# A change to a kernel

A Trainium2 kernel in Tile for eight cores. Each change is traced through the code before it is run; then its result is given, and at the end why.

## The inputs

From the reference program:

~~~python
D_MODEL = 1024
BATCH = 1
SEQ = 512
DEPTH = 2
N_META = 16
N_A = DEPTH // 2
N_B = DEPTH - N_A
N_HEADS = 8
HEAD_DIM = D_MODEL // N_HEADS
D_FF = 2816
CONV_WIDTH = 3
BLOCK = 128
PAD = (-N_META) % BLOCK
LN_EPS = 1e-5
DEEPNORM_ALPHA = (2 * DEPTH) ** 0.25
DEEPNORM_BETA = (8 * DEPTH) ** -0.25
NEG_INF = -1e30
kernel_name = "yoco_shortconv_fox_macaron_deepnorm"
_drawn_inputs = setup_float32
def setup_float32(seed: int = 0) -> dict:
    key = jax.random.key(0)
    ks = jax.random.split(key, 20)
    f32 = jnp.float32
    def nrm(k, shape, scale):
        return jax.random.normal(k, shape, f32) * scale
    d_s = D_MODEL ** -0.5
    f_s = D_FF ** -0.5
    x = nrm(ks[0], (BATCH, SEQ, D_MODEL), 1.0)
    meta = nrm(ks[1], (N_META, D_MODEL), 1.0)
    ffn1_wg = nrm(ks[2], (DEPTH, D_MODEL, D_FF), d_s)
    ffn1_wu = nrm(ks[3], (DEPTH, D_MODEL, D_FF), d_s)
    ffn1_wd = nrm(ks[4], (DEPTH, D_FF, D_MODEL), f_s * DEEPNORM_BETA)
    ffn2_wg = nrm(ks[5], (DEPTH, D_MODEL, D_FF), d_s)
    ffn2_wu = nrm(ks[6], (DEPTH, D_MODEL, D_FF), d_s)
    ffn2_wd = nrm(ks[7], (DEPTH, D_FF, D_MODEL), f_s * DEEPNORM_BETA)
    ln_gain = 1.0 + nrm(ks[8], (DEPTH, 3, D_MODEL), 0.02)
    ln_bias = nrm(ks[9], (DEPTH, 3, D_MODEL), 0.02)
    conv_w_in = nrm(ks[10], (N_A, D_MODEL, 3 * D_MODEL), d_s)
    conv_w = nrm(ks[11], (N_A, CONV_WIDTH, D_MODEL), CONV_WIDTH ** -0.5)
    conv_w_out = nrm(ks[12], (N_A, D_MODEL, D_MODEL), d_s * DEEPNORM_BETA)
    w_k = nrm(ks[13], (D_MODEL, D_MODEL), d_s)
    w_v = nrm(ks[14], (D_MODEL, D_MODEL), d_s * DEEPNORM_BETA)
    w_f = nrm(ks[15], (D_MODEL, N_HEADS), d_s * 0.5)
    kv_w = jnp.concatenate([w_k, w_v, w_f], axis=1)
    f_bias = 3.0 + nrm(ks[16], (N_HEADS,), 0.5)
    attn_w_q = nrm(ks[17], (N_B, D_MODEL, D_MODEL), d_s)
    attn_w_o = nrm(ks[18], (N_B, D_MODEL, D_MODEL), d_s * DEEPNORM_BETA)
    return {"x": x, "meta": meta,
            "ffn1_wg": ffn1_wg, "ffn1_wu": ffn1_wu, "ffn1_wd": ffn1_wd,
            "ffn2_wg": ffn2_wg, "ffn2_wu": ffn2_wu, "ffn2_wd": ffn2_wd,
            "ln_gain": ln_gain, "ln_bias": ln_bias,
            "conv_w_in": conv_w_in, "conv_w": conv_w, "conv_w_out": conv_w_out,
            "kv_w": kv_w, "f_bias": f_bias,
            "attn_w_q": attn_w_q, "attn_w_o": attn_w_o}
def setup_float32(seed=0):
    import zlib
    import numpy as np
    out = dict(_drawn_inputs(seed))
    spreads = {}
    factors = {'meta': 10.935, 'f_bias': 26.624, 'attn_w_q': 2.986}
    for name, (base, spread) in spreads.items():
        noise = np.random.default_rng([zlib.crc32(name.encode()), seed]).standard_normal(out[name].shape)
        drawn = base * np.exp(spread * noise) if base else spread * noise
        out[name] = __import__('jax').numpy.asarray(drawn.astype(out[name].dtype))
    for name, factor in factors.items():
        out[name] = (out[name] * factor).astype(out[name].dtype)
    return out
def setup_inputs():
    return {k: jnp.asarray(v).astype(jnp.bfloat16) for k, v in setup_float32(0).items()}
~~~

## The kernel

This version passes the check below.

~~~python
from concourse import mybir
import concourse.bass as bass
from concourse.masks import make_identity, make_causal_mask
CORES = ("core_a", "core_b", "hbm")
def input_shard_spec():
    return {
        "ffn1_wg": (None, None, CORES),
        "ffn1_wu": (None, None, CORES),
        "ffn1_wd": (None, CORES, None),
        "ffn2_wg": (None, None, CORES),
        "ffn2_wu": (None, None, CORES),
        "ffn2_wd": (None, CORES, None),
        "conv_w": (None, None, CORES),
        "conv_w_out": (None, CORES, None),
        "attn_w_q": (None, None, CORES),
        "attn_w_o": (None, CORES, None),
        "f_bias": (CORES,),
    }
GROUPS = [list(range(8))]
ALPHA = 4.0 ** 0.25
EPS = 1e-5
FT = ((0, 128), (128, 128), (256, 96))
SEED = -1.8343391965361263e-20
C3, CA, CB, CC = -0.31380043, 2.525840348338506, -1.675495131029699, 2.764005295886142
DG = ((0, 3), (3, 6), (6, 8))
NCH = 4
T0 = (0, 144, 272, 400)
NS = (144, 128, 128, 128)
NT0 = (18, 16, 16, 16)
KT = [(0, 16), (16, 144), (144, 272), (272, 400), (400, 528)]
BANKS = {"mm": 5, "ln": 2, "tr": 1}
LOAD_START = 15.0
LOAD_DUTY = 0.42
WARM = 0.7
NSEMS = 88
def RS(li, c):
    return False
def PR(li, c):
    return -(li * 4 + c)
class Plan:
    COLL = (0.65, 0.35)
    def __init__(self):
        self.ops = []
        self.last_w = {}
        self.readers = {}
        self.cur = 0
    def bank(self, kind):
        return {"kind": kind, "ops": [], "tile": None}
    def op(self, eng, dur, fn, r=(), w=(), b=(), prio=None, table=None, release=0.0, kind=None):
        i = len(self.ops)
        deps = set()
        for k in r:
            deps |= self.last_w.get(k, set())
            self.readers.setdefault(k, set()).add(i)
        for k in w:
            deps |= self.last_w.get(k, set()) | self.readers.get(k, set())
            self.last_w[k] = {i}
            self.readers[k] = set()
        deps.discard(i)
        for x in b:
            x["ops"].append(i)
        engs = (eng,) if isinstance(eng, str) else eng
        self.ops.append(dict(i=i, engs=engs, dur=dur, fn=fn, deps=deps, b=b, prio=self.cur if prio is None else prio, table=table, release=release, kind=kind, w=list(w)))
        return i
    @staticmethod
    def lat(a, e, b):
        if a["kind"] == "coll":
            return Plan.COLL[1]
        if a["kind"] == "rs":
            return 2.3
        if a["kind"] == "load":
            return 1.0
        if b["kind"] == "rs":
            return 0.25
        pre = Plan.COLL[0] if b["kind"] == "coll" else 0.15
        if e == "PE":
            return 0.0 if "PE" in b["engs"] else 0.2
        return pre
    def schedule(self):
        ops = self.ops
        n = len(ops)
        succ = [[] for _ in range(n)]
        for o in ops:
            for d in o["deps"]:
                succ[d].append(o["i"])
        tail = [0.0] * n
        for o in reversed(ops):
            i = o["i"]
            tail[i] = o["dur"] + max([Plan.lat(o, o["engs"][0], ops[s]) + tail[s] for s in succ[i]], default=0.0)
        pending = [len(o["deps"]) for o in ops]
        ready = [o["release"] for o in ops]
        free = {"PE": 0.0, "DVE": 0.0, "ACT": 0.0, "POOL": 0.0, "DMA": 0.0, "NET": 0.0}
        table = None
        slots = {k: [0.0] * c for k, c in BANKS.items()}
        left = {}
        cand = set(o["i"] for o in ops if not o["deps"])
        end = [0.0] * n
        start = [0.0] * n
        placed = [None] * n
        def alloc_at(o):
            t = 0.0
            for x in o["b"]:
                if "slot" not in x:
                    f = [s for s in slots[x["kind"]] if s is not None]
                    if not f:
                        return None
                    t = max(t, min(f))
            return t
        done = 0
        while done < n:
            opts = []
            for i in cand:
                o = ops[i]
                a = alloc_at(o)
                if a is None:
                    continue
                for e in o["engs"]:
                    t = max(ready[i], free[e], a)
                    opts.append((t, e, i))
            assert opts, "no operation can run"
            t0 = min(t for t, _, _ in opts)
            best = min((x for x in opts if x[0] <= t0 + 1e-9), key=lambda x: (-ops[x[2]]["prio"], -tail[x[2]], x[2]))
            t, e, i = best
            o = ops[i]
            cand.discard(i)
            dur = o["dur"]
            if e == "ACT" and o["table"] is not None and table not in o["table"]:
                table = o["table"][0]
                dur += 1.3
            for x in o["b"]:
                if "slot" not in x:
                    s = min((s for s in range(len(slots[x["kind"]])) if slots[x["kind"]][s] is not None), key=lambda s: slots[x["kind"]][s])
                    x["slot"] = s
                    slots[x["kind"]][s] = None
                    x["left"] = len(x["ops"])
                    x["end"] = 0.0
            start[i], end[i], placed[i] = t, t + dur, e
            free[e] = t + dur
            for x in o["b"]:
                x["left"] -= 1
                x["end"] = max(x["end"], t + dur + 0.2)
                if x["left"] == 0:
                    slots[x["kind"]][x["slot"]] = x["end"]
            for s in succ[i]:
                pending[s] -= 1
                ready[s] = max(ready[s], end[i] + Plan.lat(o, e, ops[s]))
                if pending[s] == 0:
                    cand.add(s)
            done += 1
        self.start, self.end, self.placed = start, end, placed
        return sorted(range(n), key=lambda i: (start[i], i))
def kernel(tc, ins, outs):
    nc = tc.nc
    bf = mybir.dt.bfloat16
    f32 = mybir.dt.float32
    i32 = mybir.dt.int32
    A = mybir.ActivationFunctionType
    Op = mybir.AluOpType
    X = mybir.AxisListType.X
    V = nc.vector
    S = nc.scalar
    G = nc.gpsimd
    out = outs[0]
    class PE:
        last = None
        def matmul(self, *a, **k):
            self.last = nc.tensor.matmul(*a, **k)
        def transpose(self, *a, **k):
            self.last = nc.tensor.transpose(*a, **k)
    T = PE()
    SYNC = mybir.DependencyInfo(mybir.DependencyClass.Sync, mybir.DependencyReason.DATA)
    RSQ = (
        (3, 2, SEED, 2, Op.mult, Op.mult, ("r",), "r2"),
        (4, 3, SEED, 1, Op.mult, Op.mult, ("r2", "v"), "w"),
        (6, 4, CB, 4, Op.add, Op.mult, ("w",), "q"),
        (7, 4, -CA, 2, Op.add, Op.mult, ("w", "r"), "f"),
        (5, 6, CC, 7, Op.add, Op.mult, ("q", "f"), "rs"),
    )
    P = Plan()
    op = P.op
    def mmt(n, cols):
        return n * max(0.027, cols * 0.000514)
    def vt_(cols, rate=0.96):
        return 0.065 + cols / rate / 1000
    with (
        tc.tile_pool(name="w", bufs=1) as wp,
        tc.tile_pool(name="act", bufs=1) as ap,
        tc.tile_pool(name="ps", bufs=1, space=bass.MemoryType.PSUM) as pp,
    ):
        made = {}
        def at(shape, dt, name):
            if name not in made:
                made[name] = ap.tile(shape, dt, name=name)
            return made[name]
        banks = {k: [pp.tile([128, 8, 128], bf, name=f"tr{i}") if k == "tr" else pp.tile([128, 512], f32, name=f"{k}{i}") for i in range(c)]
                 for k, c in BANKS.items()}
        def B(x):
            return banks[x["kind"]][x["slot"]]
        pid = nc.sync.partition_id()
        pidg = nc.gpsimd.partition_id()
        def evac(dst, src, eng):
            if eng == "ACT":
                S.copy(dst, src)
            else:
                V.tensor_copy(dst, src)
        EV = ("ACT", "DVE")
        load_clock = [0.0]
        def load(key, us, dst, src, late=True):
            rel = 1.2
            if late:
                rel = LOAD_START + load_clock[0] / LOAD_DUTY
                load_clock[0] += us
            i = op("DMA", us, lambda e: nc.sync.dma_start(out=dst(), in_=src()), w=[key], kind="load", release=rel)
            P.ops[i]["prio"] = -100 - i / 1000
            P.ops[i]["late"] = late
        xs = wp.tile([128, 4, 1024], bf, name="xs")
        xm = wp.tile([16, 1024], bf, name="xm")
        lnp_raw = wp.tile([48, 2, 128], bf, name="lnp_raw")
        cw_raw = wp.tile([128, 3], bf, name="cw_raw")
        fb_raw = wp.tile([128, 1], bf, name="fb_raw")
        W = {}
        def load_w(name, l, cols, late=True, key=None):
            t = wp.tile([128, 8, cols], bf, name=f"{name}_{l}")
            src = lambda: ins[name][l].rearrange("(k p) f -> p k f", p=128)
            n = 2 if cols > 128 else 1
            for a in range(n):
                ks = slice(a * 8 // n, (a + 1) * 8 // n)
                load((name, l, a), cols * 8 / 1310 / n, lambda ks=ks: t[:, ks], lambda ks=ks: src()[:, ks], late)
            return t, [(name, l, a) for a in range(n)]
        def load_wd(name, l, late=True):
            t = wp.tile([128, 3, 1024], bf, name=f"{name}_{l}")
            load((name, l, 0), 1.58, lambda: t[:, 0:2], lambda: ins[name][l, 0:256].rearrange("(k p) d -> p k d", p=128), late)
            load((name, l, 1), 0.6, lambda: t[0:96, 2], lambda: ins[name][l, 256:352], late)
            return t, [(name, l, 0), (name, l, 1)]
        def load_cols(name, src, offs, tot):
            t = wp.tile([128, 8, tot], bf, name=name)
            b = 0
            for i, (o, n) in enumerate(offs):
                load((name, i), 1.46 if n > 1 else 0.45, lambda b=b, n=n: t[:, :, b:b + n],
                     lambda o=o, n=n: src.rearrange("(k p) c -> p k c", p=128)[:, :, bass.ds(pid * n + o, n)])
                b += n
            return t, [(name, i) for i in range(len(offs))]
        def load_row(name):
            t = wp.tile([128, 1024], bf, name="r_" + name)
            load((name, 0), 0.8, lambda: t[:], lambda: ins[name][0])
            return t, [(name, 0)]
        def xload(c):
            load(("xs", c), 0.78, lambda: xs[:, c], lambda: ins["x"][0, c * 128:(c + 1) * 128], False)
        load(("xm",), 0.09, lambda: xm[:], lambda: ins["meta"][:, :], False)
        xload(0)
        W["g", 0, 1] = load_w("ffn1_wg", 0, 352, False)
        xload(1)
        W["u", 0, 1] = load_w("ffn1_wu", 0, 352, False)
        load(("lnp0",), 0.07, lambda: lnp_raw[:, 0], lambda: ins["ln_gain"][:, :, :].rearrange("l s (k p) -> (l s k) p", p=128), False)
        load(("lnp1",), 0.07, lambda: lnp_raw[:, 1], lambda: ins["ln_bias"][:, :, :].rearrange("l s (k p) -> (l s k) p", p=128), False)
        xload(2)
        W["d", 0, 1] = load_wd("ffn1_wd", 0, False)
        xload(3)
        load(("cw_raw",), 0.17, lambda: cw_raw[:], lambda: ins["conv_w"][0].rearrange("j c -> c j"), False)
        load(("fb_raw",), 0.06, lambda: fb_raw[:], lambda: ins["f_bias"][None, :].to_broadcast([128, 1]), False)
        wcin, wcin_k = load_cols("wcin", ins["conv_w_in"][0], ((1024, 128), (2048, 128), (0, 128)), 384)
        wcout, wcout_k = load_row("conv_w_out")
        for s in ("g", "u"):
            W[s, 0, 2] = load_w("ffn2_w" + s, 0, 352)
        W["d", 0, 2] = load_wd("ffn2_wd", 0)
        wkv, wkv_k = load_cols("wkv", ins["kv_w"], ((0, 128), (1024, 128), (2048, 1)), 257)
        for s in ("g", "u"):
            W[s, 1, 1] = load_w("ffn1_w" + s, 1, 352)
        W["d", 1, 1] = load_wd("ffn1_wd", 1)
        wq, wq_k = load_w("attn_w_q", 0, 128)
        wo, wo_k = load_row("attn_w_o")
        for s in ("g", "u"):
            W[s, 1, 2] = load_w("ffn2_w" + s, 1, 352)
        W["d", 1, 2] = load_wd("ffn2_wd", 1)
        ident = wp.tile([128, 128], bf, name="ident")
        make_identity(nc, ident[:])
        onesd = wp.tile([128, 128], bf, name="onesd")
        V.memset(onesd[:], 1.0 / 1024)
        gexp = wp.tile([128, 2, 48, 18], bf, name="gexp")
        cdiag = wp.tile([128, 3, 128], bf, name="cdiag")
        cmask = wp.tile([128, 128], bf, name="cmask")
        utri = wp.tile([128, 128], f32, name="utri")
        onesf = wp.tile([128, 128], f32, name="onesf")
        ones3 = wp.tile([3, 128], bf, name="ones3")
        fg = wp.tile([128, 6, 5], f32, name="fg")
        pre = wp.tile([128, 6], f32, name="pre")
        fc = wp.tile([128, 5, 3], bf, name="fc")
        fb = wp.tile([128, 1], f32, name="fb")
        ubuf = wp.tile([128, 2 + 528], bf, name="ubuf")
        lng = wp.tile([128, 2, 48], bf, name="lng")
        cw = wp.tile([128, 3], f32, name="cw")
        s5 = wp.tile([1, 1], bf, name="s5")
        kT = wp.tile([128, 528], bf, name="kT")
        vt = wp.tile([128, 5, 128], bf, name="vt")
        ct = wp.tile([3, 528], bf, name="ct")
        op("ACT", 0.06, lambda e: S.activation(s5[0:1, 0:1], ident[0:1, 0:1], A.Silu), w=["s5"], table=("silu",))
        wb = P.bank("mm")
        for _ in range(7):
            op("PE", 0.43, lambda e: [T.matmul(B(wb)[:, 0:128], lhsT=onesd[:], rhs=onesd[:], start=True, stop=True) for _ in range(4)], b=[wb], release=0.8)
        def setup():
            x = P.bank("tr")
            def tr(e):
                for j in range(2):
                    T.transpose(B(x)[:, j, 0:48], lnp_raw[:, j], ident[0:48, 0:48])
            op("PE", 0.15, tr, r=[("lnp0",), ("lnp1",)], w=["lngp"], b=[x])
            op("DVE", 0.2, lambda e: V.tensor_copy(lng[:], B(x)[:, 0:2, 0:48]), r=["lngp"], w=["lng"], b=[x])
            for li in range(6):
                for j in range(2):
                    op("POOL", 0.35, lambda e, j=j, li=li: G.tensor_copy(
                        gexp[:, j, li * 8:(li + 1) * 8], lng[:, j, li * 8:(li + 1) * 8].unsqueeze(2).to_broadcast([128, 8, 18])),
                        r=["lng"], w=[("gexp", j, li)])
                if li == 0:
                    op("POOL", 0.2, lambda e: G.tensor_copy(cw[:], cw_raw[:]), r=[("cw_raw",)], w=["cw"])
                    def cd(e):
                        G.memset(ubuf[:, 0:2], 0.0)
                        for j in range(3):
                            G.tensor_scalar(out=cdiag[:, j], in0=ident[:], scalar1=cw[:, j:j + 1], scalar2=None, op0=Op.mult)
                    op("POOL", 1.0, cd, r=["cw"], w=["cdiag"])
            def rest(e):
                make_causal_mask(nc, cmask[:], -1e30)
                G.memset(onesf[:], 1.0)
                G.memset(utri[:], 1.0)
                G.affine_select(out=utri[:], in_=utri[:], compare_op=Op.is_ge, fill=0.0, base=0, pattern=[[1, 128]], channel_multiplier=-1)
                G.memset(ones3[:], 1.0)
                G.memset(fg[:, 0], 1e30)
                G.memset(pre[:, 0:1], 0.0)
                G.tensor_copy(fb[:], fb_raw[:])
            op("POOL", 4.0, rest, r=[("fb_raw",)], w=["consts"])
        def transpose_in(c, dst, parts):
            for src, key, lo, n in parts:
                x = P.bank("tr")
                def tr(e, src=src, n=n, x=x):
                    for k in range(8):
                        T.transpose(B(x)[:, k, 0:n], src[:, k * 128:(k + 1) * 128], ident[0:n, 0:n])
                op("PE", 0.53 if n > 16 else 0.22, tr, r=[key], w=[("trx", c, lo)], b=[x])
                for a in (0, 4):
                    op(EV, vt_(4 * n), lambda e, a=a, lo=lo, n=n, x=x: evac(dst[:, a:a + 4, lo:lo + n], B(x)[:, a:a + 4, 0:n], e),
                       r=[("trx", c, lo)], w=[("h", c, a, lo)], b=[x])
        class Rows:
            def __init__(self, tile, flat, keys, lo=0):
                self.tile, self.flat, self.lo, self.keys = tile, flat, lo, keys
            def rhs(self, k):
                return self.tile[:, k, self.lo:] if self.flat else self.tile[:, :, k, :]
        def mm8(x, lo, n, lhs, h, rows=128):
            def f(e):
                for k in range(8):
                    T.matmul(B(x)[0:rows, lo:lo + n], lhsT=lhs(k), rhs=h.rhs(k), start=(k == 0), stop=(k == 7))
            return f
        def down(c, li, wfn, wk, rhs, rk, ks, N, nt):
            part = at([128, 64 * NT0[c]], bf, f"part{c}")[:, 0:64 * nt].rearrange("p (s k t) -> p s k t", s=8, k=8)
            for gi, (d0, d1) in enumerate(DG):
                x = P.bank("mm")
                def mm(e, d0=d0, d1=d1, x=x):
                    for d in range(d0, d1):
                        for i, (k, kn) in enumerate(ks):
                            T.matmul(B(x)[:, (d - d0) * N:(d - d0 + 1) * N], lhsT=wfn(k, kn, d), rhs=rhs[0:kn, k], start=(i == 0), stop=(i == len(ks) - 1))
                op("PE", mmt((d1 - d0) * len(ks), N), mm, r=wk + rk, w=[("dn", c, gi)], b=[x])
                op(EV, vt_((d1 - d0) * N), lambda e, d0=d0, d1=d1, x=x: evac(
                    part[:, :, d0:d1].rearrange("p s d t -> p d s t"),
                    B(x)[:, 0:(d1 - d0) * N].rearrange("p (d s t) -> p d s t", s=8, t=nt), e),
                    r=[("dn", c, gi)], w=[("part", c, gi)], b=[x])
            return part
        def ffn(c, li, l, s, h, N, nt):
            P.cur = PR(li, c)
            (wg, wgk), (wu, wuk), (wd, wdk) = W["g", l, s], W["u", l, s], W["d", l, s]
            act = at([128, 3, N], bf, f"act{c}_{N}")
            sg = at([128, 3, N], bf, f"sg{c}_{N}")
            th = at([128, 3, N], f32, f"th{c % 2}") if l == 1 else None
            for w, wk, nm in ((wg, wgk, "g"), (wu, wuk, "u")):
                x = P.bank("mm")
                for i, (f0, fn) in enumerate(FT):
                    op("PE", mmt(8, N), mm8(x, i * N, N, lambda k, w=w, f0=f0, fn=fn: w[:, k, f0:f0 + fn], h, fn),
                       r=wk + h.keys, w=[("p" + nm, c, i)], b=[x])
                for pi, (p, a, b) in enumerate(((128, 0, 2), (96, 2, 3))):
                    cols = (b - a) * N
                    pk = [("p" + nm, c, i) for i in range(a, b)]
                    src = lambda x=x, p=p, a=a, b=b: B(x)[0:p, a * N:b * N]
                    fl = lambda t, p=p, a=a, b=b: t[0:p, a:b].rearrange("p a n -> p (a n)")
                    if nm == "u":
                        op("DVE", vt_(cols), lambda e, src=src, fl=fl: V.scalar_tensor_tensor(
                            out=fl(act), in0=fl(sg), scalar=0.5 if l == 0 else 0.25, in1=src(), op0=Op.mult, op1=Op.mult),
                            r=pk + [("sg", c, pi)], w=[("act", c, pi)], b=[x])
                    elif l == 0:
                        op("ACT", 0.06 + cols / 1200, lambda e, src=src, fl=fl: S.activation(fl(sg), src(), A.Silu),
                           r=pk, w=[("sg", c, pi)], b=[x], table=("silu",))
                    else:
                        op("ACT", 0.06 + cols / 1200, lambda e, src=src, fl=fl: S.activation(fl(th), src(), A.Tanh, scale=0.5),
                           r=pk, w=[("th", c % 2, pi)], b=[x], table=("silu", "exp"))
                        op("DVE", vt_(cols), lambda e, src=src, fl=fl: V.scalar_tensor_tensor(
                            out=fl(sg), in0=fl(th), scalar=1.0, in1=src(), op0=Op.add, op1=Op.mult),
                            r=pk + [("th", c % 2, pi)], w=[("sg", c, pi)], b=[x])
            return down(c, li, lambda k, kn, d: wd[0:kn, k, d * 128:(d + 1) * 128], wdk, act, [("act", c, 0), ("act", c, 1)],
                        [(i, fn) for i, (_, fn) in enumerate(FT)], N, nt)
        def exchange(c, nt, dst, src, r, w, tile, part=None, **pat):
            sem = sems.pop()
            rs = "reduce" in pat
            def go(e):
                inc = cc.remote_dma_broadcast_einops(dst(), src(), remote_sem=sem, **pat)
                cc.wait_inc(sem, inc, acquire=[tile[:]], acquire_for_writing=[part] if rs else [])
            if not rs:
                op("DMA", 0.82 if nt == 18 else 0.73, go, r=r, w=w, kind="coll")
                return
            told = sems.pop()
            word = FLAGS[c]
            def tell(e):
                inc = cc.remote_dma_broadcast_einops(word[:, :, :], part[:, 0, 0, 0:1], remote_sem=told, repeat="R p f -> S p R f")
                cc.wait_inc(told, inc, acquire=[word[:], part])
            op("DMA", 0.05, tell, r=r, w=[("word", c)], kind="coll")
            op("NET", 0.05, go, r=r + [("word", c)], w=w + r, kind="rs")
        def reduce_ln(c, li, part, nt, hres, hk, final=False):
            n = 8 * nt
            yy = at([128, 8, 2, nt], bf, f"yy{c}_{nt}")
            y = yy[:, :, 0]
            x = P.bank("ln")
            pk = [("part", c, g) for g in range(3)]
            if RS(li, c):
                recv = RSUM[c]
                exchange(c, nt, lambda: recv[:, 0:n], lambda: part.rearrange("p s k t -> p (s k t)"), pk, [("rsum", c)], recv, part,
                         reduce="R p (S f) -> S p f", op=Op.add)
                op("DVE", vt_(n), lambda e: V.scalar_tensor_tensor(
                    out=y, in0=hres, scalar=ALPHA, in1=recv[:, 0:n].rearrange("p (k t) -> p k t", k=8), op0=Op.mult, op1=Op.add),
                   r=[("rsum", c), hk], w=[("y", c)])
            else:
                recv = RECV[c]
                exchange(c, nt, lambda: recv[:, :, 0:n], lambda: part.rearrange("p s k t -> p s (k t)"), pk, [("recv", c)], recv,
                         rearrange="R p S f -> S p R f")
                def sm8(e):
                    for r in range(8):
                        T.matmul(B(x)[:, 0:n], lhsT=ident[:], rhs=recv[:, r, 0:n], start=(r == 0), stop=(r == 7))
                op("PE", mmt(8, n), sm8, r=[("recv", c)], w=[("sum", c)], b=[x])
                op("DVE", vt_(n), lambda e: V.scalar_tensor_tensor(
                    out=y, in0=hres, scalar=ALPHA, in1=B(x)[:, 0:n].rearrange("p (k t) -> p k t", k=8), op0=Op.mult, op1=Op.add),
                   r=[("sum", c), hk], w=[("y", c)], b=[x])
            def sq(e):
                if e == "ACT":
                    S.activation(yy[:, :, 1], y, A.Square)
                else:
                    V.tensor_tensor(out=yy[:, :, 1], in0=y, in1=y, op=Op.mult)
            op(("DVE", "ACT"), vt_(n, 1.9), sq, r=[("y", c)], w=[("y2", c)])
            st = lambda a, b: B(x)[:, 160 + a * nt:160 + b * nt]
            def stats(e):
                for k in range(8):
                    T.matmul(st(0, 2), lhsT=onesd[:], rhs=yy[:, k].rearrange("p a t -> p (a t)"), start=(k == 0), stop=(k == 7))
            op("PE", mmt(8, 2 * nt), stats, r=[("y", c), ("y2", c)], w=[("st", c)], b=[x])
            sm = at([128, 8, nt], f32, f"sm{c}_{nt}")
            bc = lambda a: a.unsqueeze(1).to_broadcast([128, 8, nt])
            z = at([128, 2, 8, nt], bf, f"z{c}_{nt}")
            gk = lambda j: gexp[:, j, li * 8:(li + 1) * 8, 0:nt]
            K = lambda *a: [("lnk", c) + (i,) for i in a]
            op("ACT", 0.07, lambda e: S.activation(sm[:, 0], st(0, 1), A.Square), r=[("st", c)], w=K("m2"), b=[x])
            op("DVE", 0.09, lambda e: V.scalar_tensor_tensor(out=sm[:, 1], in0=st(1, 2), scalar=EPS, in1=sm[:, 0], op0=Op.add, op1=Op.subtract),
               r=[("st", c)] + K("m2"), w=K("v"), b=[x])
            op("DVE", vt_(n), lambda e: V.tensor_tensor(out=z[:, 0], in0=y, in1=bc(st(0, 1)), op=Op.subtract), r=[("st", c), ("y", c)], w=K("z0"), b=[x])
            op("DVE", 0.085, lambda e: V.tensor_scalar(out=sm[:, 2].bitcast(i32), in0=sm[:, 1].bitcast(i32), scalar1=1, scalar2=-1,
                                                      op0=Op.logical_shift_right, op1=Op.bitwise_xor), r=K("v"), w=K("r"))
            op("DVE", vt_(n, 1.9), lambda e: V.tensor_tensor(out=z[:, 1], in0=z[:, 0], in1=gk(0), op=Op.mult), r=K("z0") + [("gexp", 0, li)], w=K("z1"))
            for o_, a, sc, b, p0, p1, rr, ww in RSQ:
                op("DVE", 0.09, lambda e, o_=o_, a=a, sc=sc, b=b, p0=p0, p1=p1: V.scalar_tensor_tensor(
                    out=sm[:, o_], in0=sm[:, a], scalar=sc, in1=sm[:, b], op0=p0, op1=p1), r=K(*rr), w=K(ww))
            zr = at([128, 8, nt], bf, f"zr{c}_{nt}")
            op("DVE", vt_(n), lambda e: V.scalar_tensor_tensor(out=zr[:], in0=bc(sm[:, 5]), scalar=SEED * C3, in1=z[:, 1], op0=Op.mult, op1=Op.mult),
               r=K("rs", "z1"), w=K("zr"))
            if not final:
                hs = at([128, 8, nt], bf, f"hs{c}_{li % 2}_{nt}")
                op("DVE", vt_(n, 1.9), lambda e: V.tensor_tensor(out=hs[:], in0=zr[:], in1=gk(1), op=Op.add),
                   r=K("zr") + [("gexp", 1, li)], w=[("hs", c, li % 2)])
                return hs
            o = at([128, nt, 4, 2], bf, f"of{c}")
            op("DVE", vt_(n), lambda e: V.tensor_tensor(out=o[:].rearrange("p t k j -> p (k j) t"), in0=zr[:], in1=gk(1), op=Op.add),
               r=K("zr") + [("gexp", 1, li)], w=[("o", c)])
            return o
        def gather(c, li, hs, nt, flat=False):
            if flat:
                hT = HFLAT[c]
                dst, pat = hT[:].rearrange("p k (r t) -> p k r t", r=8), "R p k t -> S p k R t"
                key = ("hF", c)
            else:
                hT = HT[c, li % 2]
                dst, pat = hT[:, :, :, 0:nt], "R p k t -> S p R k t"
                key = ("hT", c, li % 2)
            exchange(c, nt, lambda: dst, lambda: hs[:], [("hs", c, li % 2)], [key], hT, repeat=pat)
            return Rows(hT if flat or nt == NT0[c] else hT[:, :, :, 0:nt], flat, [key])
        def conv(c, li, h, N, nt):
            P.cur = PR(li, c)
            t0 = T0[c]
            sb = at([128, 2, N], bf, f"cv{c}")
            xs_ = [P.bank("mm") for _ in range(3)]
            for j in range(3):
                op("PE", mmt(8, N), mm8(xs_[j], 0, N, lambda k, j=j: wcin[:, k, j * 128:(j + 1) * 128], h), r=[wcin_k[j]] + h.keys, w=[("cp", c, j)], b=[xs_[j]])
                if j == 1:
                    op("DVE", vt_(N), lambda e: V.tensor_tensor(out=ubuf[:, 2 + t0:2 + t0 + N], in0=sb[:, 0], in1=B(xs_[1])[:, 0:N], op=Op.mult),
                       r=[("cs", c, 0), ("cp", c, 1)], w=[("ub", c)], b=[xs_[1]])
                else:
                    op(EV, vt_(N), lambda e, j=j: evac(sb[:, j // 2], B(xs_[j])[:, 0:N], e), r=[("cp", c, j)], w=[("cs", c, j // 2)], b=[xs_[j]])
            x = P.bank("mm")
            def taps(e):
                for j in range(3):
                    T.matmul(B(x)[:, 0:N], lhsT=cdiag[:, j], rhs=ubuf[:, t0 + j:t0 + j + N], start=(j == 0), stop=(j == 2))
            op("PE", mmt(3, N), taps, r=["cdiag", ("ub", c)] + ([("ub", c - 1)] if c else []), w=[("cy", c)], b=[x])
            zc = at([128, 1, N], bf, f"zc{c}")
            op("DVE", vt_(N), lambda e: V.tensor_tensor(out=zc[:, 0], in0=sb[:, 1], in1=B(x)[:, 0:N], op=Op.mult), r=[("cs", c, 1), ("cy", c)], w=[("zc", c)], b=[x])
            return down(c, li, lambda k, kn, d: wcout[:, d * 128:(d + 1) * 128], wcout_k, zc, [("zc", c)], [(0, 128)], N, nt)
        def kv(c, h, N):
            P.cur = PR(2.6, c)
            x = P.bank("mm")
            op("PE", mmt(8, N), mm8(x, 0, N, lambda k: wkv[:, k, 0:128], h), r=[wkv_k[0]] + h.keys, w=[("pk", c)], b=[x])
            op(EV, vt_(N), lambda e: evac(kT[:, T0[c]:T0[c] + N], B(x)[:, 0:N], e), r=[("pk", c)], w=[("kT", c)], b=[x])
            tiles = [(0, 0, 16), (1, 16, 144)] if c == 0 else [(c + 1, 0, 128)]
            for j, a, b in tiles:
                y = P.bank("mm")
                def mm(e, a=a, b=b, y=y):
                    for k in range(8):
                        T.matmul(B(y)[0:b - a, 0:129], lhsT=h.tile[:, k, a:b], rhs=wkv[:, k, 128:257], start=(k == 0), stop=(k == 7))
                op("PE", mmt(8, 129), mm, r=wkv_k[1:] + h.keys, w=[("pv", j)], b=[y])
                op("DVE", 0.07, lambda e, a=a, b=b, j=j, y=y: V.tensor_scalar(
                    out=fg[0:b - a, 0, j:j + 1], in0=B(y)[0:b - a, 128:129], scalar1=fb[0:b - a, 0:1], scalar2=None, op0=Op.add),
                   r=[("pv", j), "consts"], w=[("fcol", j)], b=[y])
                op(EV, vt_(128), lambda e, a=a, b=b, j=j, y=y: evac(vt[0:b - a, j], B(y)[0:b - a, 0:128], e), r=[("pv", j)], w=[("vt", j)], b=[y])
        def forget(j0, j1):
            n = j1 - j0
            t = fg[:, :, j0:j1]
            x, y = P.bank("mm"), P.bank("tr")
            F = lambda *a: [("f", i, j0) for i in a]
            op("DVE", 0.08, lambda e: V.scalar_tensor_tensor(out=t[:, 1], in0=t[:, 0], scalar=-1.0, in1=t[:, 0], op0=Op.mult, op1=Op.max),
               r=[("fcol", j) for j in range(j0, j1)], w=F(1))
            op("ACT", 0.1, lambda e: S.activation(t[:, 2], t[:, 1], A.Exp, scale=-1.0), r=F(1), w=F(2), table=("exp",))
            def y0(e):
                V.tensor_scalar(out=t[:, 3], in0=t[:, 2], scalar1=-0.306852819, scalar2=1.0, op0=Op.mult, op1=Op.add)
                V.tensor_tensor(out=t[:, 3], in0=t[:, 3], in1=t[:, 2], op=Op.mult)
            op("DVE", 0.3, y0, r=F(2), w=F(3))
            op("ACT", 0.1, lambda e: S.activation(t[:, 1], t[:, 3], A.Exp), r=F(3), w=F(1, 8), table=("exp",))
            def halley(e):
                V.scalar_tensor_tensor(out=t[:, 4], in0=t[:, 2], scalar=1.0, in1=t[:, 1], op0=Op.add, op1=Op.subtract)
                V.scalar_tensor_tensor(out=t[:, 5], in0=t[:, 2], scalar=1.0, in1=t[:, 1], op0=Op.add, op1=Op.add)
                V.reciprocal(t[:, 5], t[:, 5])
                V.scalar_tensor_tensor(out=t[:, 3], in0=t[:, 0], scalar=0.0, in1=t[:, 3], op0=Op.min, op1=Op.subtract)
                V.scalar_tensor_tensor(out=t[:, 4], in0=t[:, 4], scalar=-2.0, in1=t[:, 5], op0=Op.mult, op1=Op.mult)
                V.tensor_tensor(out=t[:, 4], in0=t[:, 4], in1=t[:, 3], op=Op.add)
            op("DVE", 1.1, halley, r=F(2, 3, 8), w=F(4))
            op("DVE", 0.08, lambda e: V.tensor_tensor_scan(out=pre[:, j0 + 1:j1 + 1], data0=onesf[:, 0:n], data1=t[:, 4], initial=pre[:, j0:j0 + 1], op0=Op.mult, op1=Op.add),
               r=F(4) + ["consts", ("pre", j0)], w=[("pre", j1)])
            def cum(e):
                T.matmul(B(x)[:, j0:j1], lhsT=utri[:], rhs=t[:, 4], start=True, stop=False)
                T.matmul(B(x)[:, j0:j1], lhsT=onesf[:], rhs=pre[:, j0:j1], start=False, stop=True)
            op("PE", 0.5, cum, r=["consts", ("pre", j1)] + F(4), w=F(5), b=[x])
            def chain(e):
                ps = B(x)[:, j0:j1]
                V.tensor_scalar(out=fc[:, j0:j1, 0], in0=ps, scalar1=-1.0, scalar2=None, op0=Op.mult)
                V.scalar_tensor_tensor(out=t[:, 5], in0=ps, scalar=-1.0, in1=fc[:, j0:j1, 0], op0=Op.mult, op1=Op.subtract)
                V.tensor_copy(fc[:, j0:j1, 1], t[:, 5])
                V.tensor_tensor(out=fc[:, j0:j1, 2], in0=t[:, 5], in1=fc[:, j0:j1, 1], op=Op.subtract)
            op("DVE", 0.8, chain, r=F(5), w=F(6), b=[x])
            def tr(e):
                for j in range(j0, j1):
                    T.transpose(B(y)[0:3, j - j0], fc[:, j], ident[:])
            op("PE", 0.07 * n, tr, r=F(6), w=F(7), b=[y])
            def out_(e):
                a = j0
                if j0 == 0:
                    V.tensor_copy(ct[:, 0:16], B(y)[0:3, 0, 0:16])
                    a = 1
                V.tensor_copy(ct[:, KT[a][0]:KT[j1 - 1][1]].rearrange("p (j t) -> p j t", t=128), B(y)[0:3, a - j0:n])
            op("DVE", vt_(128 * n) + (0.08 if j0 == 0 else 0), out_, r=F(7), w=[("ct", j) for j in range(j0, j1)], b=[y])
        def attn(c, li, h, nt):
            P.cur = PR(li, c)
            N = 128
            x = P.bank("mm")
            op("PE", mmt(8, N), mm8(x, 0, N, lambda k: wq[:, k], h), r=wq_k + h.keys, w=[("pq", c)], b=[x])
            qT = at([128, N], bf, f"qT{c}")
            op("ACT", 0.17, lambda e: S.mul(qT[:], B(x)[:, 0:N], 128.0 ** -0.5), r=[("pq", c)], w=[("qT", c)], b=[x])
            nj = c + 2
            nk = KT[nj - 1][1]
            groups = [list(range(nj))] if c < 3 else [[0, 1, 2], [3, 4]]
            sm = at([128, 8], f32, f"am{c}")
            p = at([128, 528], bf, f"p{c}")
            scs = []
            for gi, js in enumerate(groups):
                sc = P.bank("mm")
                lo, hi = KT[js[0]][0], KT[js[-1]][1]
                def score(e, sc=sc, lo=lo, hi=hi, js=js):
                    T.matmul(B(sc)[:, 0:hi - lo], lhsT=qT[:], rhs=kT[:, lo:hi], start=True, stop=False, skip_group_check=True)
                    T.matmul(B(sc)[:, 0:hi - lo], lhsT=ones3[:], rhs=ct[:, lo:hi], start=False, stop=js[-1] != nj - 1, skip_group_check=True)
                    if js[-1] == nj - 1:
                        T.matmul(B(sc)[:, hi - lo - 128:hi - lo], lhsT=ident[:], rhs=cmask[:], start=False, stop=True, skip_group_check=True)
                op("PE", mmt(1, 2 * (hi - lo)) + 0.27, score, r=[("qT", c), "consts"] + [("ct", j) for j in js] + [("kT", max(0, j - 1)) for j in js], w=[("sc", c, gi)], b=[sc])
                op("DVE", vt_(hi - lo), lambda e, sc=sc, lo=lo, hi=hi, gi=gi: V.tensor_reduce(
                    out=sm[:, gi:gi + 1], in_=B(sc)[:, 0:hi - lo], axis=X, op=Op.max, negate=True), r=[("sc", c, gi)], w=[("mx", c, gi)], b=[sc])
                scs.append((sc, lo, hi))
            two = len(groups) == 2
            mk = [("mx", c, 0)]
            if two:
                op("DVE", 0.07, lambda e: V.tensor_tensor(out=sm[:, 2:3], in0=sm[:, 0:1], in1=sm[:, 1:2], op=Op.min), r=[("mx", c, 0), ("mx", c, 1)], w=[("mx", c, 2)])
                mk = [("mx", c, 2)]
            nmax = sm[:, 2:3] if two else sm[:, 0:1]
            for gi, (sc, lo, hi) in enumerate(scs):
                op("ACT", 0.1 + (hi - lo) / 1200, lambda e, sc=sc, lo=lo, hi=hi, gi=gi: S.activation(
                    p[:, lo:hi], B(sc)[:, 0:hi - lo], A.Exp, bias=nmax, accum_out=sm[:, 3 + gi:4 + gi]), r=mk + [("sc", c, gi)], w=[("p", c, gi)], b=[sc], table=("exp",))
            pk = [("p", c, gi) for gi in range(len(groups))]
            def norm(e):
                if two:
                    V.tensor_tensor(out=sm[:, 5:6], in0=sm[:, 3:4], in1=sm[:, 4:5], op=Op.add)
                V.reciprocal(sm[:, 6:7], sm[:, 5:6] if two else sm[:, 3:4])
                V.tensor_scalar(out=p[:, 0:nk], in0=p[:, 0:nk], scalar1=sm[:, 6:7], scalar2=None, op0=Op.mult)
            op("DVE", 0.75 if two else 0.5, norm, r=pk, w=[("pn", c)])
            t = P.bank("tr")
            pT = at([128, 5, 128], bf, f"pT{c}")
            def tr(e):
                for j in range(nj):
                    a, b = KT[j]
                    T.transpose(B(t)[0:b - a, j], p[:, a:b], ident[:])
            op("PE", mmt(nj, 128) + 0.2, tr, r=[("pn", c)], w=[("pt", c)], b=[t])
            op("ACT", 0.17, lambda e: S.copy(pT[0:16, 0], B(t)[0:16, 0]), r=[("pt", c)], w=[("pT", c, 0)], b=[t])
            op("DVE", vt_(128 * (nj - 1)), lambda e: V.tensor_copy(pT[:, 1:nj], B(t)[:, 1:nj]), r=[("pt", c)], w=[("pT", c, 1)], b=[t])
            po = P.bank("mm")
            def pv(e):
                for j in range(nj):
                    kn = KT[j][1] - KT[j][0]
                    T.matmul(B(po)[:, 0:128], lhsT=vt[0:kn, j], rhs=pT[0:kn, j], start=(j == 0), stop=(j == nj - 1))
            op("PE", mmt(nj, 128) + 0.2, pv, r=[("pT", c, 0), ("pT", c, 1)] + [("vt", j) for j in range(nj)], w=[("po", c)], b=[po])
            oT = at([128, 1, N], bf, f"oT{c}")
            op(EV, vt_(128), lambda e: evac(oT[:, 0], B(po)[:, 0:128], e), r=[("po", c)], w=[("oT", c)], b=[po])
            return down(c, li, lambda k, kn, d: wo[:, d * 128:(d + 1) * 128], wo_k, oT, [("oT", c)], [(0, 128)], N, nt)
        def emit(c, o):
            t = P.bank("tr")
            def tr(e):
                for j in range(2):
                    T.transpose(B(t)[0:64, j], o[:, :, :, j].rearrange("p t k -> p (t k)"), ident[:])
            op("PE", 0.13, tr, r=[("o", c)], w=[("ot", c)], b=[t])
            osb = at([64, 2, 128], bf, f"osb{c}")
            op(EV, vt_(256), lambda e: evac(osb[:], B(t)[0:64, 0:2], e), r=[("ot", c)], w=[("osb", c)], b=[t])
            od = OD[c]
            odv = od[0:64].rearrange("p k n -> p (k n)")[:, 0:2048].rearrange("p (r f) -> p r f", r=8)
            exchange(c, 16, lambda: odv, lambda: osb[:].rearrange("p j f -> p (j f)"), [("osb", c)], [("od", c)], od, repeat="R p f -> S p R f")
            outs_.append(lambda e: nc.sync.dma_start(
                out=out[0, c * 128:(c + 1) * 128].rearrange("(r t) (k f) -> (t k) r f", r=8, k=4), in_=odv))
        CS = range(NCH)
        RECV = [wp.tile([128, 8, 8 * NT0[c]], bf, name=f"recv{c}") for c in CS]
        HT = {(c, j): wp.tile([128, 8, 8, NT0[c]], bf, name=f"hT{c}_{j}") for c in CS for j in range(2)}
        HFLAT = [wp.tile([128, 8, NS[c]], bf, name=f"hF{c}") for c in CS]
        OD = [W["g", 0, 1][0], W["u", 0, 1][0], W["g", 0, 2][0], W["u", 0, 2][0]]
        RSUM = [wp.tile([128, 8 * NT0[c]], bf, name=f"rsum{c}") for c in CS]
        outs_ = []
        h = [None] * NCH
        hs = [None] * NCH
        FLAGS = [wp.tile([128, 8, 1], bf, name=f"word{c}") for c in CS]
        shared = [t[:] for t in OD + RECV + RSUM + FLAGS + list(HT.values()) + HFLAT]
        parts_ = [at([128, 64 * NT0[c]], bf, f"part{c}")[:] for c in CS]
        with tc.collective(replica_groups=GROUPS, shared_outs=shared, shared_ins=parts_, sems=NSEMS) as cc:
            sems = list(cc.sems)
            setup()
            for c in CS:
                P.cur = PR(0, c)
                t = HFLAT[c]
                lo = NS[c] - 128
                parts = [(xs[:, c], ("xs", c), lo, 128)]
                if c == 0:
                    parts.insert(0, (xm[:], ("xm",), 0, 16))
                transpose_in(c, t, parts)
                keys = [("h", c, a, p[2]) for p in parts for a in (0, 4)]
                h[c] = Rows(t, True, keys)
                nt = NT0[c]
                r0 = at([128, 8, nt], bf, f"hs{c}_1_{nt}")
                op("POOL", 0.4, lambda e, t=t, r0=r0, nt=nt: G.tensor_copy(r0[:], t[:, :, bass.ds(pidg * nt, nt)]), r=keys, w=[("hs", c, 1)])
                part = ffn(c, 0, 0, 1, h[c], NS[c], nt)
                hs[c] = reduce_ln(c, 0, part, nt, r0[:], ("hs", c, 1))
                h[c] = gather(c, 0, hs[c], nt)
            for c in CS:
                part = conv(c, 1, h[c], NS[c], NT0[c])
                hs[c] = reduce_ln(c, 1, part, NT0[c], hs[c][:], ("hs", c, 0))
                h[c] = gather(c, 1, hs[c], NT0[c])
            for c in CS:
                part = ffn(c, 2, 0, 2, h[c], NS[c], NT0[c])
                hs[c] = reduce_ln(c, 2, part, NT0[c], hs[c][:], ("hs", c, 1))
                h[c] = gather(c, 2, hs[c], NT0[c], flat=True)
            for c in CS:
                kv(c, h[c], NS[c])
                if c == 0:
                    r0 = at([128, 8, 16], bf, "hs0_2_16")
                    op("POOL", 0.4, lambda e, r0=r0: G.tensor_copy(r0[:], HFLAT[0][:, :, bass.ds(pidg * 16 + 16, 16)]), r=[("hF", 0)], w=[("hs", 0, 2)])
                    hres, hk = r0, ("hs", 0, 2)
                else:
                    hres, hk = hs[c], ("hs", c, 0)
                if c == 1:
                    forget(0, 3)
                elif c == 3:
                    forget(3, 5)
                hx = Rows(h[c].tile, True, h[c].keys, 16 if c == 0 else 0)
                part = ffn(c, 3, 1, 1, hx, 128, 16)
                hs[c] = reduce_ln(c, 3, part, 16, hres[:], hk)
                h[c] = gather(c, 3, hs[c], 16)
            for c in CS:
                part = attn(c, 4, h[c], 16)
                hs[c] = reduce_ln(c, 4, part, 16, hs[c][:], ("hs", c, 1))
                h[c] = gather(c, 4, hs[c], 16)
            for c in CS:
                part = ffn(c, 5, 1, 2, h[c], 128, 16)
                o = reduce_ln(c, 5, part, 16, hs[c][:], ("hs", c, 0), final=True)
                emit(c, o)
            for c, f in enumerate(outs_):
                i = op("DMA", 0.8, f, r=[("od", c)] + ([("sum", 3)] if c < 3 else []), kind="out")
                P.ops[i]["late"] = c < 3
            order = P.schedule()
            posts = sorted((max(0.0, P.start[i] - 1.4) if P.ops[i].get("late") and P.ops[i]["kind"] == "load" else P.start[i], i) for i in order)
            pe = [i for i in order if P.placed[i] == "PE"]
            fill = {}
            for a, b in zip(pe, pe[1:]):
                gap = P.start[b] - P.end[a]
                if gap > 0.2 and P.ops[a]["prio"] > PR(5, 3) - 0.5 and P.start[a] > 8:
                    fill[a] = min(int((gap - 0.1) * WARM / 0.066), 40)
            ET = mybir.EngineType
            with tc.manual_schedule(engines={ET.PE, ET.DVE, ET.Activation, ET.SP}):
                for _, i in posts:
                    o = P.ops[i]
                    r = o["fn"](P.placed[i])
                    for _ in range(fill.get(i, 0)):
                        T.matmul(banks["ln"][0][:, 256:384], lhsT=ident[:], rhs=ident[:], start=True, stop=True, skip_group_check=True)
                    if o.get("late") and T.last is not None:
                        tc.add_manual_dep(r.ins, T.last.ins.name, SYNC, reason="weights stay out of the way of exchanges")
~~~

## The check

Each version is built for the chip and then run in the instruction-level simulator with its race detector on. The run must end, and the outputs must be finite and agree with the reference within bounds. A version can fail by a data race, a semaphore race, a deadlock, NaN or inf, wrong values, a read of memory that it has not written, or a refusal by the build. The simulator fills memory that was never written with NaN and refuses most reads of bytes that still belong to an earlier tile. Tile gives a tile its slot at its first write; tiles of one tag take their slots in the order in which the code first writes them, while other ready work may be reordered; a deadlock over slots is found when the kernel is built.

## Change 1, to the kernel above

~~~diff
--- before.py
+++ after.py
@@ -34,7 +34,7 @@
 WARM = 0.7
 NSEMS = 88
 def RS(li, c):
-    return False
+    return li in (0, 2, 3, 5) and (li, c) != (5, 3)
 def PR(li, c):
     return -(li * 4 + c)
 class Plan:
~~~

### Trace

1. The diff has one hunk. `RS(li, c)` goes from always False to True for li in (0, 2, 3, 5), except (5, 3). That is 15 of the 24 (li, c) pairs: 4 + 4 + 4 + 3. It turns on the first branch of `reduce_ln` and the tail of `exchange` (`tell`, then `go`). Touched: `RSUM[c]`, `FLAGS[c]`, `part{c}`, one more semaphore per True pair, and the "ln" bank, which loses `sm8` for those pairs.

2. Are there enough semaphores? The old use is 24 reductions, 20 gathers and 4 emits, so 48. `told = sems.pop()` adds 15, giving 63 against `NSEMS = 88`. Each exchange pops its own, so no wait can be met by another exchange's increment.

3. Shapes. For c=0, li=0: nt=18, n=144; `part` is 8·8·18 = 1152 columns, and "R p (S f) -> S p f" gives f=144, which matches `recv[:, 0:n]` on an `RSUM[0]` of 144 columns. For c=0, li=3: nt=16, n=128, and part is the first 1024 columns, in bounds. For c=2, li=5: 1024 and 128, exact. `word` is [128, 8, 1] and its source is [128, 1], matching "R p f -> S p R f". RSUM and FLAGS were already declared and listed in `shared`; RSUM adds 288 + 3·256 bytes at most, so space is no concern.

4. Operands of the new `y` instruction: `hres` and `recv` are both bf16 in SBUF, at 128 partitions from partition 0. That is legal for VectorE and in one start quadrant, so the Trainium skill's warning on SBUF inputs in different quadrants (VectorE: DVE Perf Modes) does not apply.

5. Who writes the "ln" bank before its first read? In a True pair the bank's first user is `stats`, with `start=(k == 0)` over columns 160 up to 196. `st(0, 1)` and `st(1, 2)` are read only after it. Columns 0:n are not read in that branch. Fill matmuls land at 256:384 between whole PE operations, so no open group is cleared. This closes.

6. Does anything still name a key that is no longer written? `("sum", 3)` is used by the output stores; (5, 3) is False, so `sm8` for c=3 at li=5 still writes it. `("rsum", c)` is written by `go` before `y` reads it.

7. Reuse of `part`. `go` carries `w=w + r`, so the next `down` evacuation depends on it in the plan, and `acquire_for_writing=[part]` makes the write wait for the increment. First reuse for c=0: li=0 reduces, li=1 evacuates afterwards. Middle: li=2 then li=3, both reducing, separated the same way. Last: li=4 sends plainly, then li=5 reduces.

8. Can `word` or `rsum` be overwritten early? At li=2 a core sends its word only after its li=1 gather, which needs every core's li=1 result, hence every core's li=0 gather and its read of rsum. The chain orders both buffers. For li=2 to li=3 the flat gather does the same; for li=3 to li=5 the li=3 and li=4 gathers do.

9. Does `tell` wait for the whole of `part`? It reads `part[:, 0, 0, 0:1]`, which is s=0, k=0. `DG` group 0 writes k 0..2, group 1 k 3..5, group 2 k 6..7. The plan's `r=pk` orders issue after all three, but by region only group 0 overlaps the read. If the tracker goes by region and the collective adds no release for `shared_ins`, a peer could read k 3..7 early. The printed lines give `acquire=[word[:], part]` and `shared_ins=parts_`, which hand part's ordering to the collective; its release rule is not printed. This stays the one open risk.

10. Deadlock? Each core runs one program; `tell` precedes `go` everywhere, and for `part`, `tell` needs only local evacuations. In `schedule`, "NET" exists in `free`, and `lat` knows "rs". Late loads move 1.4 earlier but write fresh tiles, with a dependency on an already issued PE instruction. No cycle appears.

11. Values. The eight partials were summed in fp32 PSUM; now the sum is rounded to bf16 in `recv`. That adds an error near the rounding already in `part`, beside an ALPHA-scaled residual and a LayerNorm. Large drift is not expected.

12. Forecast: semaphores, shapes, keys and buffer reuse close. The riskiest new access is the peers' read of `part` in `go`, guarded by `cc.wait_inc(told, inc, acquire=[word[:], part])`. Should that not cover groups 1 and 2, a data race would be met first. The printed acquisition makes a pass somewhat likelier.

Verdict before the run: it passes the check (chance of passing: 57 in 100).

### Result

The version failed with a data race.

~~~text
concourse.bass_interp.WorkerRaceCondition: Worker process crashed during simulation: 1 (exit code 1), 2 (exit code 1), 3 (exit code 1), 4 (exit code 1), 5 (exit code 1), 6 (exit code 1), 7 (exit code 1), 8 (exit code 1)
Worker 1 raised bass_rust.RaceCondition: Multi-core race on part0_185: prior op issued by core 0, current op issued by core 4 (detected on core 0)
READ(part0_185) without proper synchronization with prior op WRITE(part0_185) which is core 0 Activation instruction #10, but this READ is only synchronized with core 0 Activation instructions through #9.
Prior Instruction I-466 : ACT TensorCopy wait:S[PE_88]>=144 out=[dt.bfloat16@part0_185_set+54:[[1152, 128], [18, 3], [144, 8], [1, 18]]] in=[dt.float32@mm0_103_set:[[512, 128], [1, 432]]]  update:S[Activation_88]++1 layer=timed_kernel
Current Instruction I-515 :  PL RemoteDMABroadcastHostgenTriggerAnt wait:S[DMAHOSTGEN1_88]>=16 out=[dt.bfloat16@rsum0_177_set:[[144, 128], [1, 144]]] in=[dt.bfloat16@part0_185_set:[[1152, 128], [1, 1152]]] contiguous_bytes=288 remote_sem=188 remote_sem_name=collective_87_88 local_sem_update=SyncUpdate(sync_type='semaphore', id=203, ant_name='DMAHOSTGEN2_88', update_mode='sem-add-imm', update_value=16, update_reg=None) src_stride_d=288 src_stride_i=262144 src_stride_j=0 dst_stride_s=0 dst_stride_i=262144 dst_stride_j=0 dim_i=128 dim_j=1 dst_shared=False cce=1 cce_dtype=6 replica_group_size=8 po [cut]
Prior Instruction Traceback:
File "kernel.py", line 714, in kernel
r = o["fn"](P.placed[i])
File "kernel.py", line 358, in <lambda>
op(EV, vt_((d1 - d0) * N), lambda e, d0=d0, d1=d1, x=x: evac(
File "kernel.py", line 203, in evac
S.copy(dst, src)
~~~

## Trying a fix

Step 9 found it: core 0's write I-466, Activation #10, starts at 54 = 3·18, group 1 of `DG`; core 4's pull I-515 is ordered through #9 only. The word's source must overlap all three groups; k 2..6 does, in one contiguous run, for every reducing pair.

~~~diff
--- before.py
+++ after.py
@@ -404,5 +404,5 @@
             word = FLAGS[c]
             def tell(e):
-                inc = cc.remote_dma_broadcast_einops(word[:, :, :], part[:, 0, 0, 0:1], remote_sem=told, repeat="R p f -> S p R f")
+                inc = cc.remote_dma_broadcast_einops(word[:, :, 0:5 * nt], part[:, 0, 2:7].rearrange("p k t -> p (k t)"), remote_sem=told, repeat="R p f -> S p R f")
                 cc.wait_inc(told, inc, acquire=[word[:], part])
             op("DMA", 0.05, tell, r=r, w=[("word", c)], kind="coll")
@@ -643,5 +643,5 @@
         h = [None] * NCH
         hs = [None] * NCH
-        FLAGS = [wp.tile([128, 8, 1], bf, name=f"word{c}") for c in CS]
+        FLAGS = [wp.tile([128, 8, 5 * NT0[c]], bf, name=f"word{c}") for c in CS]
         shared = [t[:] for t in OD + RECV + RSUM + FLAGS + list(HT.values()) + HFLAT]
         parts_ = [at([128, 64 * NT0[c]], bf, f"part{c}")[:] for c in CS]
~~~

The word now reads k=2, k=3..5 and k=6, so its send waits for all three evacuations, and a peer's pull follows all eight words. The four `word` tiles grow to 1440 + 3·1280 = 5280 bytes per partition, which should fit. For c=0 with nt=16 the destination leaves gaps in its rows, as `recv` already does. A later race on `word` or `part`, or the bf16 sum's rounding, could still have been hidden. Chance of passing: 73 in 100.

The patched version passed the check.

The pass confirms that a word read from k 2..6 orders the pulls behind all three evacuations; the patched version was not run on a chip. It cures the fault. The cost is size: each core's word grows from one column to 80 or 90, and the four `word` tiles from 64 to 5280 bytes per partition. Both hunks ran together, and no other printed place shows the same slip.

## Why change 1 failed

A send waits for those writers that its source overlaps; `r=pk` merely places the call later. The code and the message together fix this. Group (6, 8) had the same gap, though the message does not name it. While `RS` returned False, each core pushed its whole `part`, which overlaps all three writers.

A chip could be harmed too (not run): no wait keeps the word behind the later evacuations, so a skewed peer may sum stale columns.

The trace in hindsight. Step 9 found the exact gap, "by region only group 0 overlaps the read", and then left it as an open risk. It said that `acquire=[word[:], part]` and `shared_ins=parts_` hand `part`'s ordering to the collective. `cc.wait_inc` comes after the send and holds this core's later accesses to those buffers, so it cannot delay a word already issued. Nor can it order a peer's read after the sender's second and third evacuations: on the peer it holds that read only until the words have arrived. The race was reported with `part` listed in `shared_ins=parts_`, so that listing did not order it either.

The operand `part[:, 0, 0, 0:1]` beside `DG = ((0, 3), (3, 6), (6, 8))` showed the fault before the run.

Step 12 repeats the error where it lets the printed acquisition make a pass likelier. Step 10's "needs only local evacuations" stands for what `tell` reads in `part`; of those evacuations the send waited for just the first. Step 2's 63 semaphores and step 3's shapes recount correctly; the patched version later widens the word.

To carry over. When a push serves as the ready signal for a peer's pull, check that the push waits for every instruction that fills the pulled buffer, either because its source operand overlaps what each one writes or through another dependency; an acquire on the signal's arrival does not order the sender's earlier writes.
